# Accumulation layout of the weight-stationary split-float matmul helper in PSUM

A Trainium2 kernel in Tile, reviewed for correctness before it was run.

## The reference

~~~python
import math
import jax, jax.numpy as jnp
from jax import lax
import numpy as np
D_MODEL = 1024
BATCH = 1
SEQ = 256
DEPTH = 2
N_MEM = 256
N_MIXERS = 2
D_MIX = D_MODEL
XA_HEADS = 4
XA_HEAD_DIM = D_MODEL // 16
D_XA = XA_HEADS * XA_HEAD_DIM
D_TOK = D_MIX - D_XA
CONV_WIDTH = 3
ML_HEADS = 4
ML_HEAD_DIM = D_TOK // ML_HEADS
ML_CHUNK = 64
QK_CONV_WIDTH = 4
D_FF = 256 * int(math.ceil(8 * D_MODEL / 3 / 256))
LN_EPS = 1e-5
DEEPNORM_ALPHA = (2.0 * DEPTH) ** 0.25
DEEPNORM_BETA = (8.0 * DEPTH) ** -0.25
N_CONV_LAYERS = (DEPTH + 1) // 2
N_MLSTM_LAYERS = DEPTH // 2
D_IN_CONV = 3 * D_TOK + D_XA
D_IN_MLSTM = 4 * D_TOK + 2 * ML_HEADS + D_XA
kernel_name = "hybrid_shortconv_mlstm_memxattn_macaron_deepnorm"
def layer_norm(x, g, b):
    xf = x.astype(jnp.float32)
    mu = jnp.mean(xf, -1, keepdims=True)
    var = jnp.mean(jnp.square(xf - mu), -1, keepdims=True)
    y = (xf - mu) * lax.rsqrt(var + LN_EPS)
    return (y * g.astype(jnp.float32) + b.astype(jnp.float32)).astype(x.dtype)
def swiglu(x, w_gate, w_up, w_down):
    return (jax.nn.silu(x @ w_gate) * (x @ w_up)) @ w_down
def causal_dwconv(u, w):
    width = w.shape[0]
    s = u.shape[1]
    up = jnp.pad(u, ((0, 0), (width - 1, 0), (0, 0)))
    out = up[:, width - 1:width - 1 + s] * w[width - 1]
    for j in range(width - 1):
        out = out + up[:, j:j + s] * w[j]
    return out
def memory_cross_attention(q, mem_kv):
    b, s, _ = q.shape
    q = q.reshape(b, s, XA_HEADS, XA_HEAD_DIM)
    k, v = jnp.split(mem_kv, 2, -1)
    k = k.reshape(b, N_MEM, XA_HEADS, XA_HEAD_DIM)
    v = v.reshape(b, N_MEM, XA_HEADS, XA_HEAD_DIM)
    scores = jnp.einsum('bshd,bmhd->bhsm', q, k).astype(jnp.float32) * (XA_HEAD_DIM ** -0.5)
    p = jax.nn.softmax(scores, -1).astype(v.dtype)
    o = jnp.einsum('bhsm,bmhd->bshd', p, v)
    return o.reshape(b, s, D_XA)
def short_conv_mixer(u, conv_w):
    b_gate, c_gate, x_in = jnp.split(u, 3, -1)
    return b_gate * causal_dwconv(c_gate * x_in, conv_w)
def mlstm_chunkwise(q, k, v, log_i, log_f):
    b, s, _ = q.shape
    h_, dh, L = ML_HEADS, ML_HEAD_DIM, ML_CHUNK
    nc = s // L
    def to_chunks(t):
        return t.astype(jnp.float32).reshape(b, nc, L, h_, dh).transpose(1, 0, 3, 2, 4)
    def gate_chunks(g):
        return g.astype(jnp.float32).reshape(b, nc, L, h_).transpose(1, 0, 3, 2)
    qc, kc, vc = to_chunks(q), to_chunks(k) * (dh ** -0.5), to_chunks(v)
    ic, fc = gate_chunks(log_i), gate_chunks(log_f)
    causal = jnp.tril(jnp.ones((L, L), dtype=bool))
    def step(carry, xs):
        c_st, n_st, m_st = carry
        q_, k_, v_, li, lf = xs
        bcum = jnp.cumsum(lf, -1)
        log_d = bcum[..., :, None] - bcum[..., None, :] + li[..., None, :]
        log_d = jnp.where(causal, log_d, -jnp.inf)
        log_inter = bcum + m_st[..., None]
        m_t = jnp.maximum(log_inter, jnp.max(log_d, -1))
        w_intra = jnp.exp(log_d - m_t[..., None])
        w_inter = jnp.exp(log_inter - m_t)
        sc = jnp.einsum('bhtd,bhsd->bhts', q_, k_) * w_intra
        num = (jnp.einsum('bhts,bhse->bhte', sc, v_)
               + w_inter[..., None] * jnp.einsum('bhtd,bhde->bhte', q_, c_st))
        den = jnp.sum(sc, -1) + w_inter * jnp.einsum('bhtd,bhd->bht', q_, n_st)
        h = num / jnp.maximum(jnp.abs(den), jnp.exp(-m_t))[..., None]
        b_last = bcum[..., -1]
        log_w = b_last[..., None] - bcum + li
        m_new = jnp.maximum(b_last + m_st, jnp.max(log_w, -1))
        w_k = jnp.exp(log_w - m_new[..., None])
        decay = jnp.exp(b_last + m_st - m_new)
        c_new = decay[..., None, None] * c_st + jnp.einsum('bhs,bhsd,bhse->bhde', w_k, k_, v_)
        n_new = decay[..., None] * n_st + jnp.einsum('bhs,bhsd->bhd', w_k, k_)
        return (c_new, n_new, m_new), h
    init = (jnp.zeros((b, h_, dh, dh), jnp.float32),
            jnp.zeros((b, h_, dh), jnp.float32),
            jnp.zeros((b, h_), jnp.float32))
    _, hs = lax.scan(step, init, (qc, kc, vc, ic, fc))
    return hs.transpose(1, 0, 3, 2, 4).reshape(b, s, h_, dh)
def mlstm_mixer(u, b_gates, qk_conv_w, head_norm_g):
    b, s, _ = u.shape
    qk, v, o_pre, gates = jnp.split(u, [2 * D_TOK, 3 * D_TOK, 4 * D_TOK], -1)
    qk = jax.nn.silu(causal_dwconv(qk, qk_conv_w))
    q, k = jnp.split(qk, 2, -1)
    gates = gates.astype(jnp.float32) + b_gates.astype(jnp.float32)
    log_i = gates[..., :ML_HEADS]
    log_f = jax.nn.log_sigmoid(gates[..., ML_HEADS:])
    h = mlstm_chunkwise(q, k, v, log_i, log_f)
    mu = jnp.mean(h, -1, keepdims=True)
    var = jnp.mean(jnp.square(h - mu), -1, keepdims=True)
    h = (h - mu) * lax.rsqrt(var + LN_EPS) * head_norm_g.astype(jnp.float32)
    return jax.nn.sigmoid(o_pre) * h.reshape(b, s, D_TOK).astype(u.dtype)
def setup_inputs(seed: int = 0) -> dict:
    key = jax.random.key(seed)
    ks = jax.random.split(key, 20)
    nrm = jax.random.normal
    f32 = jnp.float32
    x = nrm(ks[0], (BATCH, SEQ, D_MODEL), f32)
    mem = nrm(ks[1], (BATCH, N_MEM, D_MODEL), f32)
    ln_g = 1.0 + 0.02 * nrm(ks[2], (DEPTH, 3, D_MODEL), f32)
    ln_b = 0.02 * nrm(ks[3], (DEPTH, 3, D_MODEL), f32)
    ffn_w_gate = nrm(ks[4], (DEPTH, 2, D_MODEL, D_FF), f32) * D_MODEL ** -0.5
    ffn_w_up = nrm(ks[5], (DEPTH, 2, D_MODEL, D_FF), f32) * D_MODEL ** -0.5
    ffn_w_down = nrm(ks[6], (DEPTH, 2, D_FF, D_MODEL), f32) * (D_FF ** -0.5 * DEEPNORM_BETA)
    w_kv_mem = nrm(ks[7], (DEPTH, D_MODEL, 2 * D_XA), f32) * D_MODEL ** -0.5
    w_out = nrm(ks[8], (DEPTH, D_MIX, D_MODEL), f32) * (D_MIX ** -0.5 * DEEPNORM_BETA)
    w_in_conv = nrm(ks[9], (N_CONV_LAYERS, D_MODEL, D_IN_CONV), f32) * D_MODEL ** -0.5
    conv_w = nrm(ks[10], (N_CONV_LAYERS, CONV_WIDTH, D_TOK), f32) * CONV_WIDTH ** -0.5
    w_in_mlstm = nrm(ks[11], (N_MLSTM_LAYERS, D_MODEL, D_IN_MLSTM), f32) * D_MODEL ** -0.5
    w_in_mlstm = w_in_mlstm.at[:, :, 4 * D_TOK:4 * D_TOK + 2 * ML_HEADS].multiply(0.1)
    b_i = 0.1 * nrm(ks[12], (N_MLSTM_LAYERS, ML_HEADS), f32)
    b_f = jnp.linspace(3.0, 6.0, ML_HEADS, dtype=f32) + 0.1 * nrm(ks[13], (N_MLSTM_LAYERS, ML_HEADS), f32)
    b_gates = jnp.concatenate([b_i, b_f], -1)
    qk_conv_w = nrm(ks[14], (N_MLSTM_LAYERS, QK_CONV_WIDTH, 2 * D_TOK), f32) * QK_CONV_WIDTH ** -0.5
    head_norm_g = 1.0 + 0.02 * nrm(ks[15], (N_MLSTM_LAYERS, ML_HEADS, ML_HEAD_DIM), f32)
    return {"x": x, "mem": mem, "ln_g": ln_g, "ln_b": ln_b,
            "ffn_w_gate": ffn_w_gate, "ffn_w_up": ffn_w_up, "ffn_w_down": ffn_w_down,
            "w_kv_mem": w_kv_mem, "w_out": w_out,
            "w_in_conv": w_in_conv, "conv_w": conv_w,
            "w_in_mlstm": w_in_mlstm, "b_gates": b_gates,
            "qk_conv_w": qk_conv_w, "head_norm_g": head_norm_g}
def reference(x, mem, ln_g, ln_b, ffn_w_gate, ffn_w_up, ffn_w_down, w_kv_mem, w_out,
              w_in_conv, conv_w, w_in_mlstm, b_gates, qk_conv_w, head_norm_g):
    alpha = DEEPNORM_ALPHA
    for l in range(DEPTH):
        x = layer_norm(alpha * x + 0.5 * swiglu(x, ffn_w_gate[l, 0], ffn_w_up[l, 0], ffn_w_down[l, 0]),
                       ln_g[l, 0], ln_b[l, 0])
        mem_kv = mem @ w_kv_mem[l]
        j = l // N_MIXERS
        if l % N_MIXERS == 0:
            u = x @ w_in_conv[j]
            tok = short_conv_mixer(u[..., :3 * D_TOK], conv_w[j])
        else:
            u = x @ w_in_mlstm[j]
            tok = mlstm_mixer(u[..., :4 * D_TOK + 2 * ML_HEADS], b_gates[j], qk_conv_w[j], head_norm_g[j])
        xa = memory_cross_attention(u[..., -D_XA:], mem_kv)
        mix = jnp.concatenate([tok, xa], -1) @ w_out[l]
        x = layer_norm(alpha * x + mix, ln_g[l, 1], ln_b[l, 1])
        x = layer_norm(alpha * x + 0.5 * swiglu(x, ffn_w_gate[l, 1], ffn_w_up[l, 1], ffn_w_down[l, 1]),
                       ln_g[l, 2], ln_b[l, 2])
    return x
_drawn_inputs = setup_inputs
def setup_inputs(seed=0):
    import zlib
    import numpy as np
    out = dict(_drawn_inputs(seed))
    spreads = {}
    factors = {}
    for name, (base, spread) in spreads.items():
        noise = np.random.default_rng([zlib.crc32(name.encode()), seed]).standard_normal(out[name].shape)
        drawn = base * np.exp(spread * noise) if base else spread * noise
        out[name] = __import__('jax').numpy.asarray(drawn.astype(out[name].dtype))
    for name, factor in factors.items():
        out[name] = (out[name] * factor).astype(out[name].dtype)
    return out
~~~

## The kernel before

This version passed the check below.

~~~python
from contextlib import ExitStack
import concourse.bass as bass
import concourse.tile as tile
from concourse import mybir
from concourse.masks import make_identity
from concourse._compat import with_exitstack
F32 = mybir.dt.float32
F32R = mybir.dt.float32r
AF = mybir.ActivationFunctionType
ALU = mybir.AluOpType
AX = mybir.AxisListType
P = 128
T = 256
D = 1024
KC = D // P
DFF = 2816
NG = DFF // 256
DTOK = 768
DH = 192
NH = 4
ALPHA = 4.0 ** 0.25
EPS = 1e-5
TAIL = 3
SPLIT = 1024
WARM = 16
@with_exitstack
def trunk(ctx: ExitStack, tc: tile.TileContext, d, out):
    nc = tc.nc
    pe, act, dve, pool = nc.tensor, nc.scalar, nc.vector, nc.gpsimd
    consts = ctx.enter_context(tc.tile_pool(name="consts", bufs=1))
    rawp = ctx.enter_context(tc.tile_pool(name="rawp", bufs=3))
    wp = ctx.enter_context(tc.tile_pool(name="wp", bufs=5))
    actp = ctx.enter_context(tc.tile_pool(name="actp", bufs=2))
    hp = ctx.enter_context(tc.tile_pool(name="hp", bufs=5))
    zp = ctx.enter_context(tc.tile_pool(name="zp", bufs=2))
    lnp = ctx.enter_context(tc.tile_pool(name="lnp", bufs=1))
    tp = ctx.enter_context(tc.tile_pool(name="tp", bufs=8))
    sp = ctx.enter_context(tc.tile_pool(name="sp", bufs=3))
    psy = ctx.enter_context(tc.tile_pool(name="psy", bufs=4, space=bass.MemoryType.PSUM))
    psm = ctx.enter_context(tc.tile_pool(name="psm", bufs=4, space=bass.MemoryType.PSUM))
    def ybank(name):
        return psy.tile([P, 512], F32, tag="y", name=name)
    def mbank(name):
        return psm.tile([P, 512], F32, tag="mm", name=name)
    def tmp(name):
        return tp.tile([P, 512], F32, tag="t", name=name)
    pieces = []
    def downs_after(g, xs):
        if g < max(xs, 1) or g > NG - TAIL:
            return []
        return list(range(g)) if g == xs else [g - 1]
    def ffn_pieces(l, j, xs):
        for g in range(NG):
            for kh in range(2):
                pieces.append((("gu", l, j, g, kh), d["wgu"][l, j, g, kh], 2048))
            for q in downs_after(g, xs):
                pieces.append((("wd", l, j, q), d["wd"][l, j, q], 2048))
        for g in range(NG - TAIL, NG):
            pieces.append((("wd", l, j, g), d["wd"][l, j, g], 2048))
    ffn_pieces(0, 0, 0)
    pieces.append((("mem",), d["memT"], 2048))
    for q in range(4):
        pieces.append((("kv", q), d["wkv"][q], 2048))
    for i in range(10):
        pieces.append((("wc", i), d["wconv"][i], 2048))
    for i in range(4):
        pieces.append((("wo", 0, i), d["wout"][0, i], 2048))
    ffn_pieces(0, 1, 2)
    ffn_pieces(1, 0, 2)
    for i in range(4):
        pieces.append((("wop", i), d["wop"][i], 1552))
    order = [("wm", 0), ("wv", 0, 0), ("wv", 0, 1)] + [("wm", i) for i in (1, 4, 2, 5)]
    order += [("wv", 1, 0), ("wv", 1, 1), ("wm", 3), ("wm", 6)]
    for key in order:
        src = d["wm"][key[1]] if key[0] == "wm" else d["wv"][key[1], key[2]]
        pieces.append((key, src, 2048 if key[0] == "wm" else 1536))
    for i in range(4):
        pieces.append((("wo", 1, i), d["wout"][1, i], 2048))
    ffn_pieces(1, 1, 2)
    state = {"next": 0, "used": 0}
    made = {}
    def split(raw, h, l):
        act.activation(h, raw, AF.Copy)
        dve.tensor_sub(l, raw, h.bitcast(F32))
    def new_act(name):
        return actp.tile([P, KC, 2, T], F32R, tag="a", name=name)
    def split_act(raw, a, k0, n):
        split(raw.rearrange("p (k t) -> p k t", k=n), a[:, k0:k0 + n, 0], a[:, k0:k0 + n, 1])
    def trace_piece(first=False):
        n = state["next"]
        if n >= len(pieces):
            return
        key, src, width = pieces[n]
        raw = rawp.tile([P, 2048], F32, tag="raw", name=f"raw{n}")
        state["next"] = n + 1
        if key == ("mem",):
            nc.sync.dma_start(raw, src)
            made[key] = new_act("memT")
            for q in range(2):
                split_act(raw[:, 1024 * q:1024 * q + 1024], made[key], 4 * q, 4)
            return
        h = wp.tile([P, 2048], F32R, tag="wh", name=f"wh{n}")
        l = wp.tile([P, 2048], F32R, tag="wl", name=f"wl{n}")
        made[key] = (h, l)
        if first:
            return raw, src, h, l
        if n >= 6:
            nc.sync.dma_start(raw[:, :width], src)
        for c in range(0, width, SPLIT):
            s = slice(c, min(c + SPLIT, width))
            if n < 6:
                nc.sync.dma_start(raw[:, s], src[:, s])
            split(raw[:, s], h[:, s], l[:, s])
    def get(*key):
        while state["next"] < len(pieces) and state["next"] <= state["used"] + 1:
            trace_piece()
        assert pieces[state["used"]][0] == key, (pieces[state["used"]][0], key)
        state["used"] += 1
        return made.pop(key)
    warm = consts.tile([P, 256], F32R, name="warm")
    dve.memset(warm.bitcast(F32), 0.0)
    act.activation(warm[:, :1], warm[:, :1].bitcast(F32), AF.Silu)
    wb = mbank("warm")
    for _ in range(WARM):
        pe.matmul(wb[:, :256], warm[:, :P], warm, start=True, stop=True)
    x_raw = [zp.tile([P, D], F32, tag="z", name=f"xraw{q}") for q in range(2)]
    x0 = new_act("x0")
    first = [trace_piece(first=True) for _ in range(2)]
    for k in range(KC):
        xr = x_raw[k // 4][:, (k % 4) * T:(k % 4) * T + T]
        nc.sync.dma_start(xr, d["xT"][:, k * T:(k + 1) * T])
        raw, src, h, l = first[k // 4]
        s = slice((k % 4) * 512, (k % 4) * 512 + 512)
        nc.sync.dma_start(raw[:, s], src[:, s])
        split_act(xr, x0, k, 1)
        split(raw[:, s], h[:, s], l[:, s])
    cur = {"x": x0}
    ident = consts.tile([P, P], F32, name="ident")
    make_identity(nc, ident)
    xnat = consts.tile([P, 2, D], F32, name="xnat")
    cw = consts.tile([P, 6, 3], F32, name="cw")
    qcw = consts.tile([P, 12, 4], F32, name="qcw")
    bg = consts.tile([P, 8], F32, name="bg")
    mhalf = consts.tile([P, NH], F32, name="mhalf")
    pool.memset(mhalf, -0.5)
    def mm3(o, a, b, start, stop):
        ah, al = a
        bh, bl = b
        pe.matmul(o, ah, bh, start=start, stop=False)
        pe.matmul(o, ah, bl, start=False, stop=False)
        pe.matmul(o, al, bh, start=False, stop=stop)
    def mmw(bank, w, a, k):
        for part in ((0, 1), (1, 0))[k % 2]:
            o, b = (bank[:, :T], a[:, 0]) if part else (bank, a.rearrange("p c t -> p (c t)"))
            pe.matmul(o, w[part], b, start=(k, part) == (0, 0), stop=(k, part) == (KC - 1, 0))
    def comb(o, bank):
        act.activation(o, bank[:, T:], AF.Copy)
        dve.tensor_add(o, o, bank[:, :T])
    def tsl(t):
        return slice(t * P, (t + 1) * P)
    def xpart(k, t):
        return cur["x"][:, k, 0, tsl(t)], cur["x"][:, k, 1, tsl(t)]
    def load_ln(i):
        gb = lnp.tile([P, 2, D], F32, tag="gb", name=f"gb{i}")
        nc.sync.dma_start(gb, bass.AP(tensor=d["lngb"].tensor, offset=d["lngb"].offset + i * 2 * D,
                                      ap=[[0, P], [1, 2 * D]]))
        return gb
    def rstd_of(var, n, name):
        v = sp.tile([P, n], F32, tag="ve", name=name + "v")
        dve.tensor_scalar(v, var, EPS, None, op0=ALU.add)
        r = sp.tile([P, n], F32, tag="rs", name=name + "r")
        pool.tensor_tensor(r, v, mhalf[:, :n], op=ALU.pow)
        return r
    lns = {}
    def ln_half(i, t, h, y):
        if h == 0:
            lns[i, t] = (zp.tile([P, D], F32, tag="z", name=f"z{i}_{t}"),
                         sp.tile([P, 2, 6], F32, tag="st", name=f"st{i}_{t}"))
        z, st = lns[i, t]
        s = slice(512 * h, 512 * h + 512)
        dve.scalar_tensor_tensor(z[:, s], xnat[:, t, s], ALPHA, y, op0=ALU.mult, op1=ALU.add)
        dve.bn_stats(st[:, h, :], z[:, s])
    def ln_finish(i, t, gb, nx):
        z, st = lns.pop((i, t))
        mv = sp.tile([P, 2], F32, tag="mv", name=f"mv{i}_{t}")
        dve.bn_aggr(mv, st)
        r = rstd_of(mv[:, 1:2], 1, f"ln{i}_{t}")
        for h in range(2):
            s = slice(512 * h, 512 * h + 512)
            dve.scalar_tensor_tensor(z[:, s], z[:, s], mv[:, 0:1], gb[:, 0, s],
                                     op0=ALU.subtract, op1=ALU.mult)
            dve.scalar_tensor_tensor(xnat[:, t, s], z[:, s], r, gb[:, 1, s],
                                     op0=ALU.mult, op1=ALU.add)
            if nx is None:
                (nc.sync if h == 0 else nc.scalar).dma_start(out[tsl(t), s], xnat[:, t, s])
        def transposes():
            for h in range(2):
                b = mbank(f"xt{i}_{t}_{h}")
                for c in range(4):
                    k = 4 * h + c
                    pe.transpose(b[:, c * P:(c + 1) * P], xnat[:, t, k * P:(k + 1) * P], ident)
                to_parts(nx, 4 * h, 4, t, b)
        return transposes
    def norm_both(i, gb, nx, tail):
        tr = None
        for t in range(2):
            tail(t)
            tr = ln_finish(i, t, gb, nx)
            if t == 0 and nx is not None:
                tr()
        cur["x"], cur["pending"] = nx, tr
    def pending():
        cur.pop("pending")()
    def to_parts(a, k0, n, t, bank):
        bv = bank[:, :n * P].rearrange("p (c t) -> p c t", c=n)
        hh = a[:, k0:k0 + n, 0, tsl(t)]
        act.activation(hh, bv, AF.Copy)
        dve.tensor_sub(a[:, k0:k0 + n, 1, tsl(t)], bv, hh.bitcast(F32))
    def ffn(l, j, xs_groups, i, last=False):
        hT = {}
        y = {}
        def new_h(g):
            hT[g] = hp.tile([P, 2, 2, T], F32R, tag="h", name=f"h{l}{j}_{g}")
        def gu_ws(g, outer=False):
            w = [get("gu", l, j, g, 0), get("gu", l, j, g, 1)]
            new_h(g)
            banks = {}
            def mm(fc, m, k):
                if k == 0:
                    bank = ybank if outer and g == 0 else mbank
                    banks[fc, m] = bank(f"gu{l}{j}_{g}_{fc}{m}")
                c0 = (k % 4) * 512 + m * 256 + fc * P
                wk = w[k // 4]
                mmw(banks[fc, m], (wk[0][:, c0:c0 + P], wk[1][:, c0:c0 + P]), cur["x"][:, k], k)
            if outer:
                for k in range(KC):
                    for fc in range(2):
                        for m in range(2):
                            mm(fc, m, k)
            for fc in range(2):
                t_ = tmp(f"s{l}{j}_{g}_{fc}")
                for m in range(2):
                    if not outer:
                        for k in range(KC):
                            mm(fc, m, k)
                    comb(t_[:, m * 256:(m + 1) * 256], banks[fc, m])
                    if m == 0:
                        act.activation(t_[:, :256], t_[:, :256], AF.Silu)
                dve.scalar_tensor_tensor(t_[:, 256:], t_[:, :256], 0.5, t_[:, 256:],
                                         op0=ALU.mult, op1=ALU.mult)
                hh = hT[g][:, 0, fc, :]
                act.activation(hh, t_[:, 256:], AF.Copy)
                dve.tensor_sub(hT[g][:, 1, fc, :], t_[:, 256:], hh.bitcast(F32))
        xsw = {}
        def gu_xs(g, t, mid=None):
            if t == 0:
                xsw[g] = [get("gu", l, j, g, 0), get("gu", l, j, g, 1)]
                new_h(g)
            w = xsw[g]
            b = mbank(f"gx{l}{j}_{g}_{t}")
            for k in range(KC):
                wk = w[k // 4]
                s = slice((k % 4) * 512, (k % 4) * 512 + 512)
                mm3(b, xpart(k, t), (wk[0][:, s], wk[1][:, s]), k == 0, k == KC - 1)
                if k == 5 and mid:
                    mid()
            t_ = tmp(f"sx{l}{j}_{g}_{t}")
            act.activation(t_[:, :256], b[:, :256], AF.Silu)
            dve.scalar_tensor_tensor(t_[:, 256:], t_[:, :256], 0.5, b[:, 256:],
                                     op0=ALU.mult, op1=ALU.mult)
            def rest():
                hx(g, t, t_)
            return rest
        def hx(g, t, t_):
            tb = mbank(f"hx{l}{j}_{g}_{t}")
            for fc in range(2):
                pe.transpose(tb[:, fc * P:(fc + 1) * P], t_[:, 256 + fc * P:256 + (fc + 1) * P], ident)
            tv = tb[:, :256].rearrange("p (c t) -> p c t", c=2)
            hh = hT[g][:, 0, :, tsl(t)]
            act.activation(hh, tv, AF.Copy)
            dve.tensor_sub(hT[g][:, 1, :, tsl(t)], tv, hh.bitcast(F32))
        def down(g, t, hs, w):
            for fc in range(2):
                a = (hT[g][:, 0, fc, tsl(t)], hT[g][:, 1, fc, tsl(t)])
                for h in hs:
                    if (t, h) not in y:
                        y[t, h] = ybank(f"y{l}{j}_{t}{h}")
                    s = slice(fc * D + 512 * h, fc * D + 512 * h + 512)
                    mm3(y[t, h], a, (w[0][:, s], w[1][:, s]), g == 0 and fc == 0,
                        g == NG - 1 and fc == 1)
        late = []
        for t in range(2):
            for g in range(xs_groups):
                late.append(gu_xs(g, t, pending if (t, g) == (0, xs_groups - 1) else None))
                if len(late) > 1:
                    late.pop(0)()
        for g in range(NG):
            if g == 2:
                if i == 0:
                    late_loads()
                gb = load_ln(i)
            if g >= xs_groups:
                gu_ws(g, outer=(l, j) == (0, 0) and g < 2)
                while late:
                    late.pop(0)()
            for q in downs_after(g, xs_groups):
                w = get("wd", l, j, q)
                for t in range(2):
                    down(q, t, (0, 1), w)
        nx = None if last else new_act(f"x{i}")
        ws = {g: get("wd", l, j, g) for g in range(NG - TAIL, NG)}
        def tail(t):
            for h in range(2):
                for g in range(NG - TAIL, NG):
                    down(g, t, (h,), ws[g])
                ln_half(i, t, h, y[t, h])
        norm_both(i, gb, nx, tail)
    kvs = {}
    def mem_kv(mem):
        w = [get("kv", q) for q in range(4)]
        for l in range(2):
            kvs[l] = (consts.tile([P, 2, T], F32, name=f"kT{l}"), consts.tile([P, 2, T], F32, name=f"vm{l}"))
        for c in range(4):
            b = mbank(f"kb{c}")
            for k in range(KC):
                s = slice((k % 2) * D + c * P, (k % 2) * D + (c + 1) * P)
                wk = w[k // 2]
                mmw(b, (wk[0][:, s], wk[1][:, s]), mem[:, k], k)
            comb(kvs[c // 2][0][:, c % 2], b)
        pending()
        for c in range(2):
            b = mbank(f"vb{c}")
            for k in range(KC):
                s = slice((k % 2) * D + 512, (k % 2) * D + 1024)
                wk = w[k // 2]
                mm3(b, (mem[:, k, 0, tsl(c)], mem[:, k, 1, tsl(c)]), (wk[0][:, s], wk[1][:, s]),
                    k == 0, k == KC - 1)
            for l in range(2):
                act.activation(kvs[l][1][:, c], b[:, l * 256:(l + 1) * 256], AF.Copy)
    def proj_direct(w, name, use, mid=None):
        for c in range(2):
            if c and mid:
                mid()
            o = mbank(f"{name}_{c}")[:, :T]
            for k in range(KC):
                s = slice(k * 256 + c * P, k * 256 + (c + 1) * P)
                a = cur["x"][:, k]
                pe.matmul(o, w[0][:, s], a[:, 0], start=k == 0, stop=False)
                pe.matmul(o, w[0][:, s], a[:, 1], start=False, stop=False)
                pe.matmul(o, w[1][:, s], a[:, 0], start=False, stop=k == KC - 1)
            use(c, o)
    def proj_ws(w, name, use, mid=None):
        for c in range(2):
            if c and mid:
                mid()
            b = mbank(f"{name}_{c}")
            for k in range(KC):
                s = slice(k * 256 + c * P, k * 256 + (c + 1) * P)
                mmw(b, (w[0][:, s], w[1][:, s]), cur["x"][:, k], k)
            use(c, b)
    def proj_to(o, w, name):
        proj_ws(w, name, lambda c, b: comb(o[:, c * T:(c + 1) * T], b))
    class Xattn:
        def __init__(self, l, w, mix, mid=None):
            self.l, self.mix = l, mix
            self.kT, self.v = kvs[l]
            self.qT = tmp(f"xqT{l}")
            self.p = {}
            def use(c, b):
                o = self.qT[:, c * T:(c + 1) * T]
                act.activation(o, b[:, T:], AF.Copy, scale=0.125)
                dve.scalar_tensor_tensor(o, b[:, :T], 0.125, o, op0=ALU.mult, op1=ALU.add)
            proj_ws(w, f"xq{l}", use, mid)
        def scores(self, c):
            sc = [ybank(f"sc{self.l}_{c}{e}") for e in range(2)]
            for t in range(2):
                for e in range(2):
                    r = slice(64 * e, 64 * e + 64)
                    pe.matmul(sc[e][:, t * 256:(t + 1) * 256],
                              self.qT[r, c * 256 + t * P:c * 256 + (t + 1) * P],
                              self.kT[r, c, :], start=True, stop=True)
            for e in range(2):
                n = f"{self.l}_{c}{e}"
                b = sc[e]
                nm = sp.tile([P, 2], F32, tag="nm", name="nm" + n)
                dve.tensor_reduce(nm, b.rearrange("p (t m) -> p t m", t=2), axis=AX.X, op=ALU.max,
                                  negate=True)
                p = tmp("p" + n)
                sm = sp.tile([P, 2], F32, tag="sm", name="sm" + n)
                for t in range(2):
                    act.activation(p[:, t * 256:(t + 1) * 256], b[:, t * 256:(t + 1) * 256], AF.Exp,
                                   bias=nm[:, t:t + 1], accum_out=sm[:, t:t + 1])
                ri = sp.tile([P, 2], F32, tag="ri", name="ri" + n)
                dve.reciprocal(ri, sm)
                for t in range(2):
                    dve.tensor_scalar_mul(p[:, t * 256:(t + 1) * 256], p[:, t * 256:(t + 1) * 256],
                                          ri[:, t:t + 1])
                self.p[c, e] = p
        def turn(self, c):
            for e in range(2):
                n = f"{self.l}_{c}{e}"
                p = self.p[c, e]
                tb = mbank("pT" + n)
                for mc in range(2):
                    for t in range(2):
                        pe.transpose(tb[:, mc * 256 + t * P:mc * 256 + (t + 1) * P],
                                     p[:, t * 256 + mc * P:t * 256 + (mc + 1) * P], ident)
                act.activation(p, tb, AF.Copy)
        def values(self, c):
            ob = ybank(f"xo{self.l}_{c}")
            for e in range(2):
                p = self.p.pop((c, e))
                h0 = (2 * c + e) * 64
                for mc in range(2):
                    pe.matmul(ob[64 * e:64 * e + 64, :256], self.v[:, mc, h0:h0 + 64],
                              p[:, mc * 256:(mc + 1) * 256], start=mc == 0, stop=mc == 1)
            hh = self.mix[:, 6 + c, 0]
            act.activation(hh, ob[:, :256], AF.Copy)
            dve.tensor_sub(self.mix[:, 6 + c, 1], ob[:, :256], hh.bitcast(F32))
    ORDER = [6, 7, 0, 1, 2, 3, 4, 5]
    class OutProj:
        def __init__(self, l, mix, i):
            self.l, self.mix, self.i = l, mix, i
            self.y, self.ws = {}, {}
        def part(self, q, t, hs, cs=(0, 1)):
            if q not in self.ws:
                self.ws[q] = get("wo", self.l, q)
            w = self.ws[q]
            for c in cs:
                k = ORDER[2 * q + c]
                for h in hs:
                    if (t, h) not in self.y:
                        self.y[t, h] = ybank(f"yo{self.l}_{t}{h}")
                    s = slice(c * D + 512 * h, c * D + 512 * h + 512)
                    mm3(self.y[t, h], (self.mix[:, k, 0, tsl(t)], self.mix[:, k, 1, tsl(t)]),
                        (w[0][:, s], w[1][:, s]), q == 0 and c == 0, q == 3 and c == 1)
        def head(self, q=0):
            for t in range(2):
                self.part(q, t, (0, 1))
        def rest(self, gb, parts=((1, (0, 1)), (2, (0, 1)), (3, (0, 1)))):
            nx = new_act(f"x{self.i}")
            def tail(t):
                for h in range(2):
                    for q, cs in parts:
                        self.part(q, t, (h,), cs)
                    ln_half(self.i, t, h, self.y[t, h])
            norm_both(self.i, gb, nx, tail)
    def conv_mixer(mix, between):
        for i in range(3):
            cg = tmp(f"cgs{i}")
            proj_to(cg, get("wc", 1 + 3 * i), f"cg{i}")
            between[i]()
            tt = tmp(f"ct{i}")
            proj_to(tt, get("wc", 2 + 3 * i), f"cx{i}")
            dve.tensor_mul(tt, cg, tt)
            r = tmp(f"cr{i}")
            for c in range(2):
                o = c * 256
                w = [cw[:, 2 * i + c, q:q + 1] for q in range(3)]
                act.activation(r[:, o:o + 256], tt[:, o:o + 256], AF.Copy, scale=w[2])
                for q, sh in ((0, 2), (1, 1)):
                    dve.scalar_tensor_tensor(r[:, o + sh:o + 256], tt[:, o:o + 256 - sh], w[q],
                                             r[:, o + sh:o + 256], op0=ALU.mult, op1=ALU.add)
            bt = tmp(f"cb{i}")
            proj_to(bt, get("wc", 3 + 3 * i), f"cb{i}")
            dve.tensor_mul(r, r, bt)
            rv = r.rearrange("p (c t) -> p c t", c=2)
            hh = mix[:, 2 * i:2 * i + 2, 0]
            act.activation(hh, rv, AF.Copy)
            dve.tensor_sub(mix[:, 2 * i:2 * i + 2, 1], rv, hh.bitcast(F32))
    lo, hi, al = slice(0, 64), slice(64, 128), slice(0, 128)
    HP = [((0, al), (1, lo)), ((1, hi), (2, al)), ((3, al), (4, lo)), ((4, hi), (5, al))]
    def mlstm_mixer(mix, i):
        hnb = rawp.tile([P, 2048], F32, tag="raw", name="hnb")
        nc.sync.dma_start(hnb[:, :DTOK], bass.AP(tensor=d["hng"].tensor, offset=d["hng"].offset,
                                                 ap=[[0, P], [1, DTOK]]))
        w = [get("wop", q) for q in range(4)]
        gn = sp.tile([P, 2, 8], F32, tag="gn", name="gn", bufs=1)
        ogs = None
        for t in range(2):
            banks = [ybank(f"op{t}{h}") for h in range(2)]
            for k in range(KC):
                for h in range(2):
                    n = 392 if h else 384
                    s = slice((k % 2) * 776 + 384 * h, (k % 2) * 776 + 384 * h + n)
                    mm3(banks[h][:, :n], xpart(k, t), (w[k // 2][0][:, s], w[k // 2][1][:, s]),
                        k == 0, k == KC - 1)
                if (t, k) == (0, 6):
                    pending()
            if ogs is None:
                ogt = lnp.tile([P, 2, D], F32, tag="gb", name="og").rearrange("p t c -> p (t c)")
                ogs = [ogt[:, q * DTOK:(q + 1) * DTOK] for q in range(2)]
            dve.tensor_add(gn[:, t], banks[1][:, 384:392], bg)
            for h in range(2):
                act.activation(ogs[t][:, 384 * h:384 * h + 384], banks[h][:, :384], AF.Sigmoid)
            pool.tensor_mul(ogs[t], ogs[t], hnb[:, :DTOK])
        rows = [zp.tile([P, D], F32, tag="z", name=f"rows{q}").rearrange("p (n t) -> p n t", n=4)
                for q in range(2)]
        pool.memset(rows[1][:NH, 2, :], 1.0)
        li, f, e, u = [rows[0][:NH, n, :] for n in range(4)]
        lf, tt, aa, mm_ = [rows[1][:NH, n, :] for n in range(4)]
        decays = rawp.tile([P, 2048], F32, tag="raw", name="decays")
        E = [decays[:, h * 384:(h + 1) * 384] for h in range(4)]
        def gate_rows():
            b = mbank("grows")
            for t in range(2):
                for m in range(2):
                    pe.transpose(b[:NH, m * T + t * P:m * T + (t + 1) * P], gn[:, t, 4 * m:4 * m + 4], ident)
            act.activation(rows[0][:NH, 0:2, :], b[:NH].rearrange("p (m t) -> p m t", m=2), AF.Copy)
            dve.scalar_tensor_tensor(tt, f, -1.0, f, op0=ALU.mult, op1=ALU.min)
            act.activation(e, tt, AF.Exp)
            dve.tensor_scalar(u, e, 1.0, None, op0=ALU.add)
            act.activation(lf, u, AF.Ln)
            dve.scalar_tensor_tensor(e, u, -1.0, e, op0=ALU.add, op1=ALU.subtract)
            act.activation(u, lf, AF.Exp, scale=-1.0)
            dve.scalar_tensor_tensor(tt, f, 0.0, lf, op0=ALU.min, op1=ALU.subtract)
            dve.tensor_mul(e, e, u)
            dve.tensor_add(lf, tt, e)
            dve.tensor_tensor_scan(f, aa, lf, 0.0, op0=ALU.mult, op1=ALU.add)
            dve.tensor_sub(aa, li, f)
            dve.tensor_tensor_scan(tt, aa, aa, 0.0, op0=ALU.max, op1=ALU.max)
            dve.tensor_scalar(e, tt, -1.0, None, op0=ALU.mult)
            dve.tensor_sub(mm_, e, f)
        cols = sp.tile([P, 2, 8], F32, tag="cols", name="cols", bufs=1)
        ecol = sp.tile([P, 2, NH], F32, tag="ecol", name="ecol", bufs=1)
        def columns():
            cb = mbank("cols")
            for t in range(2):
                pe.transpose(cb[:, 8 * t:8 * t + NH], aa[:, tsl(t)], ident[:NH, :NH])
                pe.transpose(cb[:, 8 * t + NH:8 * t + 8], mm_[:, tsl(t)], ident[:NH, :NH])
            dve.tensor_copy(cols.rearrange("p t c -> p (t c)"), cb[:, :16])
            act.activation(ecol, cols[:, :, NH:], AF.Exp)
        def decay(h0):
            nb = mbank(f"negm{h0}")
            for h in (h0, h0 + 1):
                o = nb[:, (h - h0) * T:(h - h0) * T + T]
                pe.matmul(o, ident[:NH, h:h + 1].to_broadcast([NH, P]), e, start=True, stop=True)
                Et = E[h]
                for t in range(2):
                    dve.tensor_add(Et[:, 256 * t:256 * t + P], o[:, tsl(t)], mask)
                    act.activation(Et[:, 256 * t:256 * t + P], Et[:, 256 * t:256 * t + P], AF.Exp,
                                   bias=cols[:, t, h:h + 1])
                last = act.activation(Et[:, P:256], o[:, P:], AF.Exp, bias=cols[:, 0, h:h + 1])
            return last.ins
        qk = [hp.tile([P, 2, 2, T], F32, tag="h", name=f"qk{n}") for n in range(3)]
        def qk_piece(which, i, mid=None):
            r = tmp(f"qr{which}{i}")
            def use(c, b):
                o = c * 256
                w = [qcw[:, 6 * which + 2 * i + c, q:q + 1] for q in range(4)]
                act.activation(r[:, o:o + 256], b, AF.Copy, scale=w[3])
                for q, sh in ((0, 3), (1, 2), (2, 1)):
                    dve.scalar_tensor_tensor(r[:, o + sh:o + 256], b[:, :256 - sh], w[q],
                                             r[:, o + sh:o + 256], op0=ALU.mult, op1=ALU.add)
            proj_direct(get("wm", (1 if which else 4) + i), f"qkp{which}{i}", use, mid)
            return lambda: act.activation(qk[i][:, which].rearrange("p c t -> p (c t)"), r, AF.Silu)
        def qkc(c, which, r, s):
            return qk[c // 2][r, which, c % 2, s]
        def mscores(h):
            b = (ybank if h < 2 else mbank)(f"ms{h}")
            for s in range(2):
                o = b[:, 0:256] if s == 0 else b[:, 256:384]
                ts_ = slice(0, 256) if s == 0 else slice(P, 256)
                for n, (c, r) in enumerate(HP[h]):
                    pe.matmul(o, qkc(c, 1, r, tsl(s)), qkc(c, 0, r, ts_), start=n == 0, stop=n == 1)
            dve.scalar_tensor_tensor(E[h][:, :384], b[:, :384], DH ** -0.5, E[h][:, :384],
                                     op0=ALU.mult, op1=ALU.mult)
        def numer(t, a):
            n = f"{t}{a}"
            r = sp.tile([P, 2], F32, tag="dn", name="dn" + n)
            v = sp.tile([P, 2], F32, tag="dv", name="dv" + n)
            st = sp.tile([P, 2, 6], F32, tag="hst", name="hst" + n)
            mv = sp.tile([P, 2, 2], F32, tag="hmv", name="hmv" + n)
            b = mbank("num" + n)
            bv = b[:, :386].rearrange("p (a e) -> p a e", a=2)
            for c in range(2):
                h = 2 * a + c
                for s in range(t + 1):
                    lhs = E[h][:, 256:384] if s == 1 else E[h][:, tsl(t)]
                    pe.matmul(bv[:, c, :], lhs, v1[s][:, h, :], start=s == 0, stop=s == t)
            for c in range(2):
                dve.bn_stats(st[:, c, :], bv[:, c, :DH])
                dve.bn_aggr(mv[:, c, :], st[:, c, :])
            dve.tensor_copy(r, bv[:, :, DH])
            dve.scalar_tensor_tensor(r, r, -1.0, r, op0=ALU.mult, op1=ALU.max)
            dve.tensor_tensor(r, r, ecol[:, t, 2 * a:2 * a + 2], op=ALU.max)
            dve.scalar_tensor_tensor(v, r, EPS, r, op0=ALU.mult, op1=ALU.mult)
            dve.tensor_add(v, v, mv[:, :, 1])
            pool.tensor_tensor(r, v, mhalf[:, :2], op=ALU.pow)
            for c in range(2):
                o = ogs[t][:, DH * (2 * a + c):DH * (2 * a + c) + DH]
                dve.scalar_tensor_tensor(o, bv[:, c, :DH], mv[:, c, 0:1], o,
                                         op0=ALU.subtract, op1=ALU.mult)
                act.activation(o, o, AF.Copy, scale=r[:, c:c + 1])
        v1 = [hp.tile([P, NH, DH + 1], F32, tag="h", name=f"v1_{t}") for t in range(2)]
        for t in range(2):
            pool.memset(v1[t][:, :, DH:], 1.0)
        vw = {}
        def values(h, t):
            if t == 0:
                vw[h] = [get("wv", h, q) for q in range(2)]
            b = ybank(f"v{t}{h}")
            for k in range(KC):
                w = vw[h][k // 4]
                s = slice((k % 4) * 384, (k % 4) * 384 + 384)
                mm3(b[:, :384], xpart(k, t), (w[0][:, s], w[1][:, s]), k == 0, k == KC - 1)
            act.activation(v1[t][:, 2 * h:2 * h + 2, :DH], b[:, :384].rearrange("p (a e) -> p a e", a=2),
                           AF.Copy)
        def tokens(t, h):
            b = mbank(f"tk{t}{h}")
            for c in range(3):
                pe.transpose(b[:, c * P:(c + 1) * P], ogs[t][:, (3 * h + c) * P:(3 * h + c + 1) * P],
                             ident)
            to_parts(mix, 3 * h, 3, t, b)
        xa = Xattn(1, get("wm", 0), mix, gate_rows)
        values(0, 0)
        values(0, 1)
        k0 = qk_piece(1, 0, lambda: xa.scores(0))
        xa.scores(1)
        columns()
        q0 = qk_piece(0, 0, lambda: decay(0))
        with tc.issue_after(decay(2)):
            k0()
            q0()
        k1 = qk_piece(1, 1, lambda: xa.turn(0))
        k1()
        mscores(0)
        qk_piece(0, 1, lambda: xa.values(0))()
        xa.turn(1)
        values(1, 0)
        xa.values(1)
        mscores(1)
        values(1, 1)
        numer(0, 0)
        qk_piece(1, 2, lambda: numer(1, 0))()
        qk_piece(0, 2)()
        o = OutProj(1, mix, i)
        tokens(0, 0)
        tokens(1, 0)
        o.head(0)
        mscores(2)
        mscores(3)
        o.part(1, 0, (0, 1))
        numer(0, 1)
        numer(1, 1)
        o.part(1, 1, (0, 1))
        for t in range(2):
            o.part(2, t, (0, 1), (0,))
        tokens(0, 1)
        tokens(1, 1)
        o.rest(load_ln(i), ((2, (1,)), (3, (0, 1))))
    def late_loads():
        nc.sync.dma_start(xnat, d["xnat"])
        nc.sync.dma_start(cw, d["cw"])
        nc.sync.dma_start(qcw, d["qcw"])
        nc.sync.dma_start(bg, bass.AP(tensor=d["bg"].tensor, offset=d["bg"].offset, ap=[[0, P], [1, 8]]))
    mask = consts.tile([P, P], F32, name="mask")
    pool.memset(mask, 0.0)
    pool.affine_select(out=mask, in_=mask, pattern=[[1, P]], compare_op=ALU.is_ge, fill=-1e30,
                       base=0, channel_multiplier=-1)
    ffn(0, 0, 0, 0)
    mem = get("mem")
    mem_kv(mem)
    mix = new_act("mix0")
    xa = Xattn(0, get("wc", 0), mix)
    gb = load_ln(1)
    def scores():
        xa.scores(0)
        xa.scores(1)
    def values(c):
        xa.turn(c)
        xa.values(c)
    conv_mixer(mix, [scores, lambda: values(0), lambda: values(1)])
    o = OutProj(0, mix, 1)
    o.head()
    o.rest(gb)
    ffn(0, 1, 2, 2)
    ffn(1, 0, 2, 3)
    mlstm_mixer(new_act("mix1"), 4)
    ffn(1, 1, 2, 5, last=True)
def _layouts(i):
    import numpy as np
    c = np.ascontiguousarray
    a = {}
    def colmajor(w, width):
        n = w.shape[1] // width
        return c(w.reshape(KC, P, n, width).transpose(2, 1, 0, 3).reshape(n, P, KC * width))
    a["xT"] = c(i["x"][0].T.reshape(KC, P, T).transpose(1, 0, 2).reshape(P, KC * T))
    a["memT"] = c(i["mem"][0].T.reshape(KC, P, T).transpose(1, 0, 2).reshape(P, KC * T))
    a["xnat"] = c(i["x"][0].reshape(2, P, D).transpose(1, 0, 2))
    a["lngb"] = c(np.stack([i["ln_g"], i["ln_b"]], axis=2).reshape(6, 2, D))
    g = np.stack([i["ffn_w_gate"], i["ffn_w_up"]], axis=3)
    g = g.reshape(2, 2, 2, 4, P, 2, NG, 256)
    a["wgu"] = c(g.transpose(0, 1, 6, 2, 4, 3, 5, 7).reshape(2, 2, NG, 2, P, 2048))
    a["wd"] = c(i["ffn_w_down"].reshape(2, 2, NG, 2, P, D).transpose(0, 1, 2, 4, 3, 5)
                .reshape(2, 2, NG, P, 2048))
    a["wkv"] = c(i["w_kv_mem"].reshape(2, 4, 2, P, 2, 256).transpose(1, 3, 2, 4, 0, 5).reshape(4, P, 2048))
    a["wout"] = c(i["w_out"].reshape(2, KC, P, D)[:, [6, 7, 0, 1, 2, 3, 4, 5]]
                  .reshape(2, 4, 2, P, D).transpose(0, 1, 3, 2, 4).reshape(2, 4, P, 2048))
    wc = colmajor(i["w_in_conv"][0], 256)
    a["wconv"] = c(wc[[9, 3, 6, 0, 4, 7, 1, 5, 8, 2]])
    wm = i["w_in_mlstm"][0]
    a["wop"] = c(wm[:, 2304:3080].reshape(4, 2, P, 776).transpose(0, 2, 1, 3).reshape(4, P, 1552))
    a["wv"] = c(wm[:, 1536:2304].reshape(2, 4, P, 2, 384).transpose(3, 0, 2, 1, 4).reshape(2, 2, P, 1536))
    qk = colmajor(c(wm[:, :1536]), 256)
    xq = colmajor(c(wm[:, 3080:3336]), 256)
    a["wm"] = c(np.concatenate([xq, qk[3:6], qk[0:3]], axis=0))
    a["cw"] = c(i["conv_w"][0].reshape(3, 6, P).transpose(2, 1, 0))
    a["qcw"] = c(i["qk_conv_w"][0].reshape(4, 12, P).transpose(2, 1, 0))
    a["bg"] = c(i["b_gates"][0].reshape(8))
    a["hng"] = c(i["head_norm_g"][0].reshape(DTOK))
    return a
def kernel(**inputs):
    import numpy as np
    import concourse.bacc as bacc
    from concourse.bass_utils import run_bass_kernel_spmd
    arrays = _layouts({k: np.asarray(v) for k, v in inputs.items()})
    nc = bacc.Bacc("TRN2", target_bir_lowering=False, num_devices=1)
    d = {k: nc.dram_tensor(f"in_{k}", v.shape, mybir.dt.from_np(v.dtype), kind="ExternalInput").ap()
         for k, v in arrays.items()}
    out = nc.dram_tensor("out", (T, D), F32, kind="ExternalOutput").ap()
    with tile.TileContext(nc) as tc:
        trunk(tc, d, out)
    r = run_bass_kernel_spmd(nc, [{f"in_{k}": v for k, v in arrays.items()}], core_ids=[0])
    return r.results[0]["out"].reshape(1, T, D)
~~~

## The change

The helper `mmw` forms a product of split operands: high weight times high and low activation, plus low weight times high activation. The new form sends both activation halves of the high-weight matmul to the same 256 PSUM columns, through an output pattern that visits the columns twice. All three partial products then add up inside the accumulator. The low-weight matmul now opens the group at `k == 0` and closes it at `k == KC - 1`, so that the double-visiting matmul always accumulates.

~~~diff
--- before.py
+++ after.py
@@ -149,11 +149,14 @@
         pe.matmul(o, ah, bh, start=start, stop=False)
         pe.matmul(o, ah, bl, start=False, stop=False)
         pe.matmul(o, al, bh, start=False, stop=stop)
     def mmw(bank, w, a, k):
-        for part in ((0, 1), (1, 0))[k % 2]:
-            o, b = (bank[:, :T], a[:, 0]) if part else (bank, a.rearrange("p c t -> p (c t)"))
-            pe.matmul(o, w[part], b, start=(k, part) == (0, 0), stop=(k, part) == (KC - 1, 0))
+        o = bank[:, :T]
+        for part in ((1, 0), (0, 1))[k % 2]:
+            if part:
+                pe.matmul(o, w[1], a[:, 0], start=k == 0, stop=k == KC - 1)
+            else:
+                pe.matmul(o.unsqueeze(1).to_broadcast([P, 2, T]), w[0], a, start=False, stop=False)
     def comb(o, bank):
         act.activation(o, bank[:, T:], AF.Copy)
         dve.tensor_add(o, o, bank[:, :T])
     def tsl(t):
~~~

## The check

The check is the build for the chip, then a run in the instruction-level simulator with its race detector on. The run must end, and the outputs must be finite and agree with the reference within bounds. The ways it can end:

A. it passes
B. a data race: two accesses to the same memory (SBUF, PSUM or DRAM) that nothing orders, a PSUM bank conflict among them
C. a semaphore race: a wait that different increments can meet, or an increment or clear that is not ordered with a wait and can change what the wait sees
D. deadlock or hang: instructions wait on each other for ever, whether the build finds the cycle, the simulator stops, or the run times out
E. NaN or inf turns up in an output or on the way
F. wrong values: finite, but they differ from the reference by more than the check allows
G. a read of memory that was never written or still holds another tile's data, or an access out of bounds
H. the build refuses the kernel: no space, an operand or instruction that the hardware rules do not allow, or a check of the builder such as low-precision accumulation
I. the chip stops the program with an error

## The review, before the run

**Least trusted place: the consumers of the bank, which did not change.** Before, part 0 wrote all 512 columns: hi·hi in `bank[:, :T]` and hi·lo in `bank[:, T:]`. Now `o = bank[:, :T]`. Both matmuls write only inside `o`: `pe.matmul(o, w[1], a[:, 0], ...)` and `pe.matmul(o.unsqueeze(1).to_broadcast([P, 2, T]), w[0], a, ...)`. The second pattern is [partition, 2 at step 0, 256 at step 1], so it never leaves columns 0..255. Columns 256..511 of the tile have no writer.

The readers still take both halves. `comb` begins with `act.activation(o, bank[:, T:], AF.Copy)`. `Xattn.use` begins with `act.activation(o, b[:, T:], AF.Copy, scale=0.125)`. Every user of `mmw` ends in one of these two: `gu_ws`, the key half of `mem_kv`, and `proj_ws` through `proj_to` or `Xattn`.

**First occurrence.** `ffn(0, 0, 0, 0)` calls `gu_ws(0, outer=True)`, which takes four `ybank` tiles. These are the first uses of the four `psy` slots; the warm-up wrote an `mbank`, and only its first 256 columns. After 8 trips of `k`, `comb(t_[:, 0:256], banks[0, 0])` reads 256 columns that nothing ever wrote.

In the simulator those bytes are NaN. The ScalarE copy is the first to read them. Once slots recycle, the same read would meet bytes of an earlier tile, which the simulator refuses.

No flag rescues this. By the Trainium skill's PSUM page, a matmul with `start` clears the written-bits of the whole 2 KiB bank but leaves the data alone, so the upper half is not zeroed.

**Start and stop flags.** At k = 0 the order is (1, 0), so the low-weight matmul comes first with `start=True` and overwrites 256 columns. The broadcast matmul then accumulates with `start=False`. At k = 7 the order is (0, 1), so the low-weight matmul comes last with `stop=True`. Each column receives 8 × 3 = 24 contributions, the right sum, provided both visits within one instruction accumulate.

**Step-0 output.** Each column is visited twice by one matmul, 256 columns apart. The PSUM page describes element-by-element accumulation where the bit is set, which favours it, but shows no case of a repeated element in one instruction. A builder check could refuse it, or the simulator could keep only one of the two additions. The output has 2 × 256 = 512 elements, within the one-bank limit. The shape [P, 2, T] matches `a`, which is `cur["x"][:, k]` or `mem[:, k]`.

**Groups sharing a bank.** Each `mmw` group has a bank of its own. In `outer` mode four groups are open, in four separate banks, so no `start` clears another group's bits. Safe.

**Ordering.** All matmuls are on TensorE in program order. Tile orders the ScalarE and VectorE reads after the matmuls on the tile, and slots are released after the last reader. No manual semaphore is touched. Slot counts and the piece stream are unchanged, so there is no new deadlock.

**Paths not affected.** `mm3`, `proj_direct`, `mscores`, `decay` and `numer` issue their own matmuls and read only what they write. In `mem_kv`, the values use `mm3` over the full bank.

**If the data were finite.** The low half would already be in `o`, and `comb` would add stale columns on top, giving wrong values. There is no path to a pass without changing `comb` and `Xattn.use`.

What remains open is how the failure first shows: as the unwritten read itself, as a NaN, or as a build refusal of the step-0 destination.

Chances: A 2%, B 2%, C 0%, D 1%, E 24%, F 7%, G 47%, H 16%, I 1%.

Forecast: G

## The result

The version was refused by the build.

~~~text
AssertionError: Matmult output 0 (gu00_0_00_191): the access pattern [[512, 128], [0, 2], [1, 256]] ([step, count] pairs, steps in elements) names some elements more than once. No semaphore wait can go between two writes of one instruction, and bass does not define which of them stays (an accumulating DMA loses additions). Name each element once, or split the instruction into several, each waiting for the one before to complete.
  line 306, in ffn: gu_ws(g, outer=(l, j) == (0, 0) and g < 2)
  line 242, in gu_ws: mm(fc, m, k)
  line 237, in mm: mmw(banks[fc, m], (wk[0][:, c0:c0 + P], wk[1][:, c0:c0 + P]), cur["x"][:, k], k)
  line 158, in mmw: pe.matmul(o.unsqueeze(1).to_broadcast([P, 2, T]), w[0], a, start=False, stop=False)
~~~

## Why

The cause is the output operand of the changed line, `pe.matmul(o.unsqueeze(1).to_broadcast([P, 2, T]), w[0], a, start=False, stop=False)`. `o` is `bank[:, :T]`, 256 columns. The broadcast adds a dimension of count 2 and step 0. The tool prints the result as `[[512, 128], [0, 2], [1, 256]]`: 128 partitions, then 2 × 256 = 512 writes per partition that land on 256 distinct elements. Every column is named twice by one instruction. The builder refused this output for that reason.

The place can be counted out. `ffn(0, 0, 0, 0)` runs `gu_ws(0, outer=True)`. Its loop starts with `k == 0`, `fc == 0`, `m == 0`, and the bank name `gu{l}{j}_{g}_{fc}{m}` gives `gu00_0_00`, which matches the message. For `k == 0` the order is `(1, 0)`. The low-weight matmul into plain `o` is traced first and raises nothing. The broadcast matmul is traced second and is refused. No `comb` call has been traced by then, and nothing has been simulated.

The version before used the same activation operand differently. Its `(bank, a.rearrange("p c t -> p (c t)"))` sent hi·hi to columns 0..255 and hi·lo to columns 256..511, each element once, and `comb` added the halves afterwards. That version passed.

No repair is shown. The smallest change that the evidence supports is to restore the old `mmw`. The text of the passing version is exactly that, so this cures the fault rather than hiding it.

To keep the aim of summing all three products in PSUM, the broadcast line can become two matmuls: `w[0]` with `a[:, 0]` and `w[0]` with `a[:, 1]`, both into `o`, both with `start=False, stop=False` (not run). `proj_direct` in the passing version already issues three matmuls per `k` into one 256-column region in this way. The flags on the low-weight matmul can stay: it comes first at `k == 0` and last at `k == KC - 1`.

Splitting alone would not be enough. The new `mmw` writes nothing in columns 256..511, but `comb` still runs `act.activation(o, bank[:, T:], AF.Copy)` and `Xattn.use` still runs `act.activation(o, b[:, T:], AF.Copy, scale=0.125)`. Both must read only the first `T` columns and drop their second addition (not run). This second fault lies in the code but did not produce the message, because the build stopped first.

The part order, the `start` and `stop` conditions and the slot counts have nothing to do with the refusal.

The evidence does not settle what PSUM, in the simulator or on a chip, would have held after a double visit. It also does not settle whether the read of the unwritten half would first be reported as such or as a NaN.

## On a chip

Nothing shown settles what a trn2 matmul does when one output element is named twice; the message says that no semaphore wait can go between the two writes and that which of them stays is not defined. The second fault would do harm: by the Trainium skill's PSUM page, `start` clears the written-bits and not the data, and data persists within a process, across tiles and kernels, so `comb` would add leftovers from columns 256..511. The first kernel in a fresh process would find zeros there until a full-width tile had used the bank.

## The review in hindsight

The review put H at 16% and forecast G. It did find the repeated elements: "Each column is visited twice by one matmul", with 2 × 256 = 512 writes on 256 columns, and "A builder check could refuse it". It weighed the point by accumulation rules, "which favours it", though it noted that the page shows no such case, and ranked the refusal below the unwritten read.

That step took hardware accumulation between matmuls as support for a repeated element within one matmul. Nothing on the PSUM page covers that, as the review itself said.

The order of events should also have counted for more. The check builds before it simulates. The refused matmul is the second one traced in `gu_ws(0)`, at `k == 0`, while the first `comb` comes only after all eight trips of `k`. An unusual output operand on that path therefore gets the first chance to fail, ahead of any unwritten read.

The finding that `comb` and `Xattn.use` still read `bank[:, T:]` stands as a real second fault by reading, though no run reached it.

## What to carry to other kernels

When a change turns an instruction's output into a broadcast or any step-0 pattern, multiply the counts and compare with the distinct elements: here 512 writes on 256 elements were refused at build. A repeated source is a different matter from a repeated destination; sum into the same PSUM columns with separate matmuls, as `proj_direct` does. When a producer stops writing part of a bank, visit every reader of that part, and when two faults are found, rank them by the stage that meets each first.
